# A change to a kernel

A Trainium2 kernel in raw Bass. Each change is traced through the code before it is run; then its result is given, and at the end why.

## The inputs

From the reference program:

~~~python
D_MODEL = 1024
BATCH = 1
SEQ = 256
DEPTH = 1
PLE_DIM = 256
D_FF = 2816
MLA_HEADS = 8
MLA_NOPE = 64
MLA_ROPE = 32
MLA_QK = MLA_NOPE + MLA_ROPE
MLA_V = 64
MLA_Q_RANK = 256
MLA_KV_RANK = 128
ROPE_THETA = 10000.0
DIFF_HEADS = 4
DIFF_QK = 64
DIFF_V = 2 * DIFF_QK
MIX_WIDTH = MLA_HEADS * MLA_V + DIFF_HEADS * DIFF_V
IN_SIZES = (MLA_Q_RANK, MLA_KV_RANK, MLA_ROPE,
            DIFF_HEADS * 2 * DIFF_QK, DIFF_HEADS * 2 * DIFF_QK, DIFF_HEADS * DIFF_V)
N_IN = sum(IN_SIZES)
IN_OFFSETS = [int(v) for v in np.cumsum(IN_SIZES)[:-1]]
Q_BLOCK = 128
EPS = 1e-6
DEPTH_2 = 2
N_EVEN = (DEPTH_2 + 1) // 2
N_ODD = DEPTH_2 // 2
HG_HEADS = 4
HG_DK = 128
HG_DV = 128
HG_WIDTH = HG_HEADS * HG_DK
HG_CHUNK = 32
CV_CH = D_MODEL - HG_HEADS * HG_DV
CV_K = 31
IN_COLS = 4 * HG_WIDTH + 2 * CV_CH
POOL_WINDOWS = (2, 4, 8, 16)
POOL_GROUPS = len(POOL_WINDOWS)
POOL_CH = D_MODEL // POOL_GROUPS
MEM_LEN = 256
XA_HEADS = 4
XA_DH = D_MODEL // XA_HEADS
LN_EPS = 1e-5
RMS_EPS = 1e-6
def setup_inputs(seed=0):
    out = dict(first_inputs(seed))
    for name, value in second_inputs(seed + 1).items():
        if name != "x":
            out[name + "_2"] = value
    return out
def setup_inputs(seed=0):
    import zlib
    import numpy as np
    out = dict(_drawn_inputs(seed))
    spreads = {}
    factors = {'g_ffn1': 5.415,
     'g_mix': 3.133,
     'g_q_lat': 8.0,
     'g_kv_lat': 8.0,
     'g_mla_q': 8.0,
     'g_mla_k': 8.0,
     'g_diff_q': 6.005,
     'g_diff_k': 6.309,
     'g_diff_sub': 5.774,
     'g_ffn2': 7.943,
     'g_ple_in': 8.0,
     'b_ple_gate': 8.0,
     'g_ple_out': 6.263,
     'lb_param_2': 6.795,
     'mem_ln_g_2': 8.0,
     'mem_ln_b_2': 5.492,
     'hg_norm_g_2': 8.0,
     'cv_b_2': 64.0,
     'cv_ln_g_2': 64.0,
     'cv_ln_b_2': 64.0,
     'pool_scale_2': 8.0}
    for name, (base, spread) in spreads.items():
        noise = np.random.default_rng([zlib.crc32(name.encode()), seed]).standard_normal(out[name].shape)
        drawn = base * np.exp(spread * noise) if base else spread * noise
        out[name] = __import__('jax').numpy.asarray(drawn.astype(out[name].dtype))
    for name, factor in factors.items():
        out[name] = (out[name] * factor).astype(out[name].dtype)
    return out
~~~

## The kernel

This version passes the check below. Parts that the changes do not touch are left out, as marked.

~~~python
import math
from contextlib import ExitStack
import numpy as np
import concourse.bass as bass
from concourse import mybir
F32 = mybir.dt.float32
F32R = mybir.dt.float32r
I32 = mybir.dt.int32
ALU = mybir.AluOpType
ACT = mybir.ActivationFunctionType
AX_X = mybir.AxisListType.X
P = 128
S = 256
D = 1024
DC = D // P
D_FF = 2816
FJ = D_FF // P
Q_RANK, KV_RANK = 256, 128
MLA_HEADS, NOPE, ROPE, MLA_V = 8, 64, 32, 64
DIFF_HEADS, DIFF_QK, DIFF_V = 4, 64, 128
HG_HEADS, HG_CHUNK = 4, 32
NCHUNK = S // HG_CHUNK
CV_CH, CV_K = 512, 31
CC = CV_CH // P
POOL_WINDOWS = (2, 4, 8, 16)
XA_HEADS = 4
ALPHA = 4 ** 0.25
LN_EPS, RMS_EPS = 1e-5, 1e-6
LAMBDA_INIT = 0.8 - 0.6 * math.exp(0.0)
SCALE_MLA = (NOPE + ROPE) ** -0.5
SCALE_DIFF = DIFF_QK ** -0.5
SCALE_XA = (D // XA_HEADS) ** -0.5
BIG = 3e38
MAGIC = float(0x5F3759DF)
TILES = 8
BLK = TILES * P
RAW = 6
RING = 3
FFN_BLOCKS = 3 * FJ
WARM = 22
LAYOUT = [("ffn1", FFN_BLOCKS), ("w_in", 16), ("mem0a", 2), ("kup", 1), ("vup", 1), ("mem0b", 1), ("qup", 2), ("mem0c", 13),
# ... lines 42 to 45 left out
FIRST = {}
COUNT = dict(LAYOUT)
NB = 0
# ... lines 49 to 51 left out
PRM = {}
NPRM = 0
# ... lines 54 to 59 left out
CST = {}
NCST = 0
# ... lines 62 to 68 left out
    def put(name, a):
        c[:a.shape[0], CST[name]:CST[name] + a.shape[1]] = a
# ... lines 71 to 102 left out
def build(nc, xT, memT, pT, prm_d, cst_d, w_d, out):
    with ExitStack() as ctx:
        def sb(name, shape, dt=F32):
            return ctx.enter_context(nc.sbuf_tensor(name, shape, dt))
        def sem(name):
            return ctx.enter_context(nc.semaphore(name))
        PB = [ctx.enter_context(nc.psum_tensor(f"bank{i}", [P, 512], F32)) for i in range(8)]
# ... lines 110 to 113 left out
        SX = S + 2
# ... lines 115 to 125 left out
        rstd = sb("rstd", [P, S])
        mu = sb("mu", [P, S])
        rlat = sb("rlat", [P, 512])
        rv = sb("rv", [P, 512])
        stat_sum = rv[:, :]
        rt = sb("rt", [P, 512])
        rows = sb("rows", [32, 512])
        small = sb("small", [P, 192])
        ARENA = 12544
# ... lines 135 to 146 left out
        wsum = [small[:, 184 + 4 * k:188 + 4 * k] for k in range(2)]
        def col(name, k=0, n=1, rows=P):
            return prm[0:rows, PRM[name] + k:PRM[name] + k + n]
        def const(name, a, n, rows=P):
            return cst[0:rows, CST[name] + a:CST[name] + a + n]
        ident = const("ident", 0, P)
        causal = const("causal", 0, P)
        def rows_of(name, h, rows=P):
            return const(name, 30 - 2 * h, 32, rows)
        def spread(h, n=P):
            return const("spread", h * P, n, 32)
        def region(at, *shape):
            n = 1
            for k in shape:
                n *= k
            v = arena[:, at:at + n]
            assert at + n <= ARENA
            if len(shape) == 2:
                v = v.rearrange("p (a b) -> p a b", b=shape[1])
            if len(shape) == 3:
                v = v.rearrange("p (a b c) -> p a b c", b=shape[1], c=shape[2])
            return v, at + n
# ... lines 169 to 190 left out
        UB = S + CV_K - 1
        NG = HG_HEADS * NCHUNK
        ub, at = region(0, CC, UB)
        conv, at = region(at, CC, S)
        ag, at = region(at, CC, S)
        s0 = at
        logf, at = region(at, HG_HEADS, S)
        eb, _ = region(s0, HG_HEADS, S)
        sc, _ = region(s0, 2, 512)
        s1 = at
        bsum, at = region(at, HG_HEADS, S)
        go_on, at = region(at, HG_HEADS, S)
        ho_sq_buf, _ = region(s1, HG_HEADS, S)
        s2 = at
        hk, at = region(at, HG_HEADS, S)
        hq, at = region(at, HG_HEADS, S)
        hv, at = region(at, 2, 512)
        s3 = at
        kt, at = region(at, HG_HEADS, S)
        kend_t, _ = region(s3, 2, 512)
        sig_g, at = region(at, HG_HEADS, S)
        hg, at = region(at, HG_HEADS, S)
        ho = ag
        conv_sig_buf = hq
        state = [xs[:, 4 * k:4 * k + 4, 1, :].rearrange("p c (n v) -> p c n v", v=P) for k in range(2)]
        def state_of(h, n):
            return state[h % 2][:, n // 2, n % 2, :]
        xq = q_mla
        WPAD = max(POOL_WINDOWS)
        win = []
        at = 0
        for _ in range(8):
            buf, at = region(at, 2, WPAD + S)
            win.append(buf)
        pool_p, at = region(at, DC, S)
        def sems(names):
            return [sem(n) for n in names.split()]
        x_in = [sem(f"x_in{k}") for k in range(2)]
# ... lines 229 to 249 left out
        e_plus, e_last, e_minus, e_end, qt_ready, kend_dif, kt_ready, kend = sems(
            "e_plus e_last e_minus e_end qt_ready kend_dif kt_ready kend")
        sc_ps, sc_ready, kend_ps, kend_tr, ds_ps, st_ready, ho_ps, ho_sq, ho_stat, ho_rows, ho_bc = sems(
            "sc_ps sc_ready kend_ps kend_tr ds_ps st_ready ho_ps ho_sq ho_stat ho_rows ho_bc")
        g_sig, g_silu, hy_f, hy_hi, hy_lo = sems("g_sig g_silu hy_f hy_hi hy_lo")
        conv_done, conv_sq, conv_stat, conv_t, conv_ln, cy_f, cy_hi, cy_lo = sems(
            "conv_done conv_sq conv_stat conv_t conv_ln cy_f cy_hi cy_lo")
        xq_evac, xo_hi, xo_lo, ln_ready, gb_hi, gb_lo, pool_chain, xn_pool, pool_ready, pool_hi, pool_lo = sems(
            "xq_evac xo_hi xo_lo ln_ready gb_hi gb_lo pool_chain xn_pool pool_ready pool_hi pool_lo")
        RES = {v: 8 * (v - 1) for v in range(1, 11)}
        NORMED = [0, 1, 2, 3, 5, 6, 7, 8, 9, 10]
        SQ = {v: 8 * k for k, v in enumerate(NORMED)}
        STAT = {v: k + 1 for k, v in enumerate(NORMED)}
        FILL = {v: 8 * k for k, v in enumerate([0, 1, 2, 3, 4, 5, 6, 8, 9])}
        SUM = {v: 6 * k for k, v in enumerate([2, 5, 6, 9])}
        LNQ = {v: k for k, v in enumerate([5, 6, 8, 9])}
        TR = {5: 0, 8: 8, 10: 16}
        XN = {5: 0, 7: 8, 8: 16, 10: 24}
        LN_COL = {5: 0, 6: 16, 7: 32, 8: 8, 9: 24, 10: 40}
        STAT_BANK = {0: 0, 1: 6, 2: 0, 3: 6, 5: 0, 6: 0, 7: 4, 8: 0, 9: 0, 10: 6}
        FREE = {1: FIRST["w_in"], "mix": FIRST["mem0a"], 2: FIRST["ffn2"], 3: FIRST["ple_proj"], 4: FIRST["mem1a"],
                "hy": FIRST["mem1b"], 5: FIRST["xa_q0"], "xo0": FIRST["xa_o0"], 6: FIRST["ffn3"], "pool": FIRST["mem1c"],
                8: FIRST["xa_q1"], "xo1": FIRST["xa_o1"], 9: FIRST["ffn4"]}
        POOL_BLOCKS = [(FIRST["w_in"], FIRST["ffn2"] + RING), (FIRST["ple_proj"], FIRST["ffn3"] + RING),
                       (FIRST["mem1c"], FIRST["ffn4"] + RING)]
        def pool_made(b):
            return sum(min(max(b - first, 0), end - first) for first, end in POOL_BLOCKS)
        def by_pool(b):
            return any(first <= b < end for first, end in POOL_BLOCKS)
        HEADS = [("diff", h, 0) for h in range(DIFF_HEADS)] + [("mla", h, 0) for h in range(MLA_HEADS)]
        NH = len(HEADS)
        XA = [[("xa", h, l) for h in range(XA_HEADS)] for l in range(2)]
        KV_FILL = (0, 1, 2, 3, 4, 8, 11)
        KV_FREE = 16 - len(KV_FILL)
        UP_BANK = (4, 5, 2, 3)
        PP_BANK = (4, 5, 7, 0)
        XQ_BANK = (6, 7, 4, 5, 6, 7, 6, 7)
        BC_BANK = (0, 1, 4, 5)
        def half(bank, k):
            return PB[bank][:, (k % 2) * S:(k % 2) * S + S]
        def bc(ap, n):
            return ap.rearrange("p (o s) -> p o s", o=1).broadcast_to([ap.shape[0], n, ap.shape[1]])
        def out_bank(n):
            return 4 + (n + 2) % 4
        def flat(ap):
            return ap.rearrange("p a b -> p (a b)")
# ... lines 296 to 318 left out
        def _(pool):
            def part_lo(b, i=0):
                pool.wait_ge(hi_ready, b + 1 + RAW * i)
                nc.gpsimd.tensor_tensor(w_lo[:, b % RING, :], w_raw[:, b % RAW, :], w_hi[:, b % RING, :].bitcast(F32),
                                        ALU.subtract).then_inc(lo_pool, 1)
            def normed(v):
# ... lines 325 to 327 left out
                for c in range(0, DC, 2):
                    w = xs[:, c:c + 2, 0, :]
                    nc.gpsimd.tensor_tensor(w, w, bc(rstd[:], 2), ALU.mult).then_inc(pool_chain, 1)
                    pool.wait_ge(pool_chain, 8 * k + c + 1)
                    nc.gpsimd.tensor_tensor(w, w, bc(mu[:], 2), ALU.add).then_inc(pool_chain, 1)
                    pool.wait_ge(pool_chain, 8 * k + c + 2)
                    for j in (c, c + 1):
# ... lines 335 to 351 left out
        def _(act):
            act.dma_start(prm[:], prm_d).then_inc(prm_in, 16)
            nb = [0]
            def part_hi(b, i=0):
                act.wait_ge(raw_in[b % RAW], 16 * (b // RAW + 1) + 16 * i)
                if b >= RING:
                    act.wait_ge(block_done, b - RING + 1 + RAW * i)
                nc.scalar.activation(w_hi[:, b % RING, :], w_raw[:, b % RAW, :], ACT.Copy).then_inc(hi_ready, 1)
            def behind(b, i=0):
                if b + RING < NB:
                    part_hi(b + RING, i)
            def blk():
                behind(nb[0])
                nb[0] += 1
                return nb[0] - 1
            def done(b, i=0):
                act.wait_ge(block_done, b + 1 + RAW * i)
            def square(v, c):
                act.wait_ge(res_ready, RES[v] + c + 1)
                nc.scalar.activation(xs[:, c, 1, :], xs[:, c, 0, :], ACT.Square).then_inc(sq_ready, 1)
            def rms_hi(v, g, c):
                if c == 0 and v:
                    act.wait_ge(block_done, FREE[v])
                nc.scalar.activation(x_hi[:, c, :], xs[:, c, 0, :], ACT.Copy, scale=col(g, c)).then_inc(xh_ready, 1)
            def ln_gain(v, c):
                act.wait_ge(t_ready, TR[v] + c + 1)
                at = LN_COL[v] + c
                g, h = (col("ln_g", at), col("ln_b", at)) if v == 10 else (ln_ga[:, at:at + 1], ln_ba[:, at:at + 1])
                nc.scalar.activation(xs[:, c, 0, :], xs[:, c, 0, :], ACT.Identity, scale=g, bias=h).then_inc(xn_ready, 1)
            def ln_hi(v):
                act.wait_ge(block_done, FREE[v])
                for k, name in enumerate(("ln_g", "ln_b")):
                    nc.scalar.activation(xw_hi[:, :, S + k:S + k + 1], col(name, LN_COL[v], DC).rearrange("p (c o) -> p c o", o=1),
                                         ACT.Copy).then_inc(gb_hi, 1)
                for c in range(DC):
                    nc.scalar.activation(x_hi[:, c, :], xs[:, c, 0, :], ACT.Copy, scale=col("ln_g", LN_COL[v] + c)).then_inc(xh_ready, 1)
            def ffn(f, b0):
                def sig(j, b, par, i=0):
                    act.wait_ge(ffn_z, FJ * f + j + 1 + 2 * i)
                    nc.scalar.activation(sig_buf[:, par, :], z_buf[:, par, :], ACT.Sigmoid).then_inc(ffn_sig, 1)
                def hidden_hi(j, par, i=0):
                    act.wait_ge(ffn_h, FJ * f + j + 1 + 2 * i)
                    nc.scalar.activation(h_hi[:, par, :], u_buf[:, par, :], ACT.Copy).then_inc(ffn_hh, 1)
                def step(j, b, par, i=0):
                    behind(b, i)
                    behind(b + 1, i)
                    sig(j, b + 1, par, i)
                    behind(b + 2, i)
                    hidden_hi(j, par, i)
# ... lines 401 to 409 left out
            def mem_blocks(l, lo, hi):
                for m in range(lo, hi):
                    b = blk()
                    if m < DC:
                        done(b)
                        nc.scalar.activation(k_mem[l][:, m, :], half(6 + m % 2, 0), ACT.Copy).then_inc(mem_evac, 1)
                    elif m % 2:
                        c = (m - DC) // 2
                        done(b)
                        nc.scalar.activation(v_mem[l][:, :, c * S:(c + 1) * S],
                                             PB[6 + c % 2][:, :].rearrange("p (t n) -> p t n", n=S),
                                             ACT.Copy).then_inc(mem_evac, 1)
# ... lines 422 to 435 left out
            def turned(n):
                act.wait_ge(t_ps, n + 1)
                nc.scalar.activation(flat(pt_buf[:, n % 2, :, :]), PB[2 + n % 2][:, :], ACT.Copy).then_inc(t_copy, 1)
# ... lines 439 to 617 left out
            for t in range(2):
                act.wait_ge(kend_ps, t + 1)
                nc.scalar.activation(kend_t[:, t, :], PB[2 + t][:, :], ACT.Copy).then_inc(kend_tr, 1)
            def gate_sigmoid(h):
                done(blk())
                nc.scalar.activation(sig_g[:, h, :], half(6 + h % 2, h // 2), ACT.Sigmoid).then_inc(g_sig, 1)
            gate_sigmoid(0)
            for h in range(HG_HEADS):
                if h < HG_HEADS - 1:
                    gate_sigmoid(h + 1)
                else:
                    mem_blocks(1, 2, 3)
                act.wait_ge(ho_ps, h + 1)
                nc.scalar.activation(ho[:, h, :], half(4 + h % 2, 0), ACT.Copy)
                nc.scalar.activation(ho_sq_buf[:, h, :], half(4 + h % 2, 0), ACT.Square).then_inc(ho_sq, 1)
            mem_blocks(1, 3, 4)
            for c in range(CC):
                act.wait_ge(conv_done, c + 1)
                nc.scalar.activation(xs[:, c, 1, :], conv[:, c, :], ACT.Square).then_inc(conv_sq, 1)
            mem_blocks(1, 4, 5)
            mem_blocks(1, 5, 6)
            for c in range(CC):
                act.wait_ge(conv_t, c + 1)
                nc.scalar.activation(conv_sig_buf[:, c, :], conv[:, c, :], ACT.Sigmoid, scale=col("cv_g", c), bias=col("cv_lnb", c))
                nc.scalar.activation(conv[:, c, :], conv[:, c, :], ACT.Identity, scale=col("cv_g", c),
                                     bias=col("cv_lnb", c)).then_inc(conv_ln, 1)
            act.wait_ge(block_done, FREE["hy"])
            for h in range(HG_HEADS):
                act.wait_ge(hy_f, h + 1)
                nc.scalar.activation(x_hi[:, h, :], ho[:, h, :], ACT.Copy).then_inc(hy_hi, 1)
            for c in range(CC):
                act.wait_ge(cy_f, c + 1)
                nc.scalar.activation(x_hi[:, 4 + c, :], conv[:, c, :], ACT.Copy).then_inc(cy_hi, 1)
            mem_blocks(1, 6, 7)
            for c in range(DC):
# ... lines 653 to 681 left out
        def _(dve):
            nb = [0]
            chain = [0]
            def link(ins):
                ins.then_inc(vec_chain, 1)
                chain[0] += 1
                dve.wait_ge(vec_chain, chain[0])
            def mark(ins):
                ins.then_inc(vec_chain, 1)
                chain[0] += 1
            def settle():
                dve.wait_ge(vec_chain, chain[0])
            def part_lo(b, i=0):
                if by_pool(b):
                    return
                dve.wait_ge(hi_ready, b + 1 + RAW * i)
                nc.vector.tensor_tensor(w_lo[:, b % RING, :], w_raw[:, b % RAW, :], w_hi[:, b % RING, :].bitcast(F32),
                                        ALU.subtract).then_inc(lo_ready, 1)
            def behind(b, i=0):
                if b + RING < NB:
                    part_lo(b + RING, i)
            def blk():
                behind(nb[0])
                nb[0] += 1
                return nb[0] - 1
            def done(b, i=0):
                dve.wait_ge(block_done, b + 1 + RAW * i)
            def low(dst, src, hi, signal):
                nc.vector.tensor_tensor(dst, src, hi.bitcast(F32), ALU.subtract).then_inc(signal, 1)
            def low_gain(dst, src, g, hi, signal):
                nc.vector.scalar_tensor_tensor(dst, src, g, hi.bitcast(F32), ALU.mult, ALU.subtract).then_inc(signal, 1)
            def rsqrt(y, v):
                rsqrt_guess(y, v)
                return rsqrt_steps(y, v, 3)
            def rsqrt_guess(y, v):
                t = rt[0:y.shape[0], 0:y.shape[1]]
                link(nc.vector.tensor_scalar(t.bitcast(I32), v.bitcast(I32), 1, None, ALU.logical_shift_right))
                link(nc.vector.tensor_scalar(y.bitcast(I32), t.bitcast(I32), -1.0, MAGIC, ALU.mult, ALU.add))
            def rsqrt_steps(y, v, steps):
                t = rt[0:y.shape[0], 0:y.shape[1]]
                for k in range(steps):
                    link(nc.vector.tensor_tensor(t, y, y, ALU.mult))
                    link(nc.vector.scalar_tensor_tensor(t, t, -0.5, v, ALU.mult, ALU.mult))
                    last = nc.vector.scalar_tensor_tensor(y, t, 1.5, y, ALU.add, ALU.mult)
                    if k < steps - 1:
                        link(last)
                return last
            def norm_rows(src, n):
                link(nc.vector.tensor_scalar(rv[0:32, 0:S], src, 1.0 / n, RMS_EPS, ALU.mult, ALU.add))
                return rsqrt(rows[:, 0:S], rv[0:32, 0:S])
            def rms_stat(v):
                dve.wait_ge(stat_ready, STAT[v])
                link(nc.vector.tensor_scalar(rv[:, 0:S], PB[STAT_BANK[v]][:, 0:S], 1.0 / D, RMS_EPS, ALU.mult, ALU.add))
                rsqrt(rstd[:], rv[:, 0:S]).then_inc(rstd_ready, 1)
                dve.wait_ge(rstd_ready, v + 1)
            def rms_lo(v, g, lo=0, hi=DC):
                for c in range(lo, hi):
                    dve.wait_ge(xh_ready, FILL[v] + c + 1)
                    low_gain(x_lo[:, c, :], xs[:, c, 0, :], col(g, c), x_hi[:, c, :], xl_ready)
            def ln_stat(bank, n, r, m):
                link(nc.vector.tensor_scalar(m, PB[bank][:, 0:S], 1.0 / n, None, ALU.mult))
                link(nc.vector.tensor_tensor(rt[:, 0:S], m, m, ALU.mult))
                link(nc.vector.scalar_tensor_tensor(rv[:, 0:S], PB[bank][:, S:2 * S], 1.0 / n, rt[:, 0:S], ALU.mult,
                                                    ALU.subtract))
                link(nc.vector.tensor_scalar(rv[:, 0:S], rv[:, 0:S], 0.0, LN_EPS, ALU.max, ALU.add))
                link(rsqrt(r, rv[:, 0:S]))
                return nc.vector.scalar_tensor_tensor(m, m, -1.0, r, ALU.mult, ALU.mult)
            def centre(view, c, r, m, signal):
                w = view[:, c:c + 2, :]
                link(nc.vector.tensor_tensor(w, w, bc(r, 2), ALU.mult))
                for k in range(2):
                    nc.vector.tensor_tensor(view[:, c + k, :], view[:, c + k, :], m, ALU.add).then_inc(signal, 1)
            def ln_operand(v):
                for k, name in enumerate(("ln_g", "ln_b")):
                    dve.wait_ge(gb_hi, 2 * LNQ[v] + k + 1)
                    low(xw_lo[:, :, S + k:S + k + 1], col(name, LN_COL[v], DC).rearrange("p (c o) -> p c o", o=1),
                        xw_hi[:, :, S + k:S + k + 1], gb_lo)
                for c in range(DC):
                    dve.wait_ge(xh_ready, FILL[v] + c + 1)
                    low_gain(x_lo[:, c, :], xs[:, c, 0, :], col("ln_g", LN_COL[v] + c), x_hi[:, c, :], xl_ready)
                dve.wait_ge(stat_ready, STAT[v])
                ln_stat(STAT_BANK[v], D, rstd[:], mu[:]).then_inc(ln_ready, 1)
                dve.wait_ge(ln_ready, LNQ[v] + 1)
            def update(c, src, alpha=1.0, scale_y=None):
                x = xs[:, c, 0, :]
                if scale_y is None:
                    ins = nc.vector.scalar_tensor_tensor(x, x, alpha, src, ALU.mult, ALU.add)
                else:
                    ins = nc.vector.scalar_tensor_tensor(x, src, scale_y, x, ALU.mult, ALU.add)
                ins.then_inc(res_ready, 1)
            def add_up(v, c):
                if not 1 <= c <= 6:
                    return
                dve.wait_ge(sq_ready, SQ[v] + c + 1)
                part = [xs[:, k, 1, :] if v == 2 else flat(xs[:, k, :, :]) for k in range(DC)]
                acc = stat_sum[:, 0:part[0].shape[1]]
                if c > 1:
                    dve.wait_ge(sum_ready, SUM[v] + c - 1)
                nc.vector.tensor_tensor(acc, part[0] if c == 1 else acc, part[c], ALU.add).then_inc(sum_ready, 1)
            def ffn(f, b0):
                def front(j, b, par, i=0):
# ... lines 783 to 785 left out
                    if f < 2:
                        nc.vector.tensor_tensor(z, gate_ps[:, 0:S], rstd[:], ALU.mult).then_inc(ffn_z, 1)
                        nc.vector.tensor_tensor(u, up_ps[:, 0:S], rstd[:], ALU.mult).then_inc(ffn_u, 1)
                        return
                    n, w = 2 * (FJ * (f - 2) + j) + 4 * i, wsum[par]
                    nc.vector.tensor_copy(w[:, 0:2], gate_ps[:, S:SX]).then_inc(ffn_w, 1)
                    nc.vector.tensor_copy(w[:, 2:4], up_ps[:, S:SX]).then_inc(ffn_w, 1)
                    nc.vector.tensor_tensor(z, gate_ps[:, 0:S], rstd[:], ALU.mult).then_inc(ffn_r, 1)
                    dve.wait_ge(ffn_w, n + 2)
                    nc.vector.tensor_scalar(c_buf[:, 0, :], mu[:], w[:, 0:1], w[:, 1:2], ALU.mult, ALU.add).then_inc(ffn_c, 1)
                    nc.vector.tensor_scalar(c_buf[:, 1, :], mu[:], w[:, 2:3], w[:, 3:4], ALU.mult, ALU.add).then_inc(ffn_c, 1)
                    dve.wait_ge(ffn_r, n + 1)
                    dve.wait_ge(ffn_c, n + 1)
                    nc.vector.tensor_tensor(z, z, c_buf[:, 0, :], ALU.add).then_inc(ffn_z, 1)
                    nc.vector.tensor_tensor(u, up_ps[:, 0:S], rstd[:], ALU.mult).then_inc(ffn_r, 1)
                    dve.wait_ge(ffn_r, n + 2)
                    dve.wait_ge(ffn_c, n + 2)
                    nc.vector.tensor_tensor(u, u, c_buf[:, 1, :], ALU.add).then_inc(ffn_u, 1)
                def back(j, par, i=0):
                    n = FJ * f + j + 1 + 2 * i
                    z, u = z_buf[:, par, :], u_buf[:, par, :]
                    dve.wait_ge(ffn_sig, n)
                    nc.vector.tensor_tensor(z, z, sig_buf[:, par, :], ALU.mult).then_inc(ffn_a, 1)
                    dve.wait_ge(ffn_a, n)
                    dve.wait_ge(ffn_u, n)
                    nc.vector.tensor_tensor(u, u, z, ALU.mult).then_inc(ffn_h, 1)
                def rest(j, par, i=0):
                    dve.wait_ge(ffn_hh, FJ * f + j + 1 + 2 * i)
                    low(h_lo[:, par, :], u_buf[:, par, :], h_hi[:, par, :], ffn_hl)
                def step(j, b, par, i=0):
                    behind(b, i)
                    behind(b + 1, i)
                    front(j, b + 1, par, i)
                    back(j, par, i)
                    behind(b + 2, i)
                    rest(j, par, i)
# ... lines 822 to 849 left out
            def mem_blocks(lo, hi):
                for m in range(lo, hi):
                    blk()
# ... lines 853 to 888 left out
            def head_lo(n, head):
                kind, h, l = head
                o = PB[4 + n % 2]
                if kind == "mla":
                    r = slice(MLA_V * (h % 2), MLA_V * (h % 2) + MLA_V)
                    dve.wait_ge(mla_hi, h + 1)
                    low(x_lo[r, h // 2, :], o[r, 0:S], x_hi[r, h // 2, :], mla_lo)
                elif kind == "xa":
                    dve.wait_ge(xo_hi, XA_HEADS * l + h + 1)
                    low(x_lo[:, 2 * h:2 * h + 2, :], o[:, :].rearrange("p (c s) -> p c s", s=S), x_hi[:, 2 * h:2 * h + 2, :],
                        xo_lo)
# ... lines 900 to 953 left out
            for n in range(16):
                b = blk()
                if n < 12:
                    done(b)
                    dst = lat[:, n, :] if n < 4 else dq[:, n - 4, :] if n < 8 else dk[:, n - 8, :]
                    nc.vector.tensor_tensor(dst, half(4 + n % 4, 0), rstd[:], ALU.mult).then_inc(win_evac, 1)
                if n < 2:
                    dve.wait_ge(lat_hi, n + 1)
# ... lines 962 to 966 left out
                if n == 7:
# ... lines 968 to 972 left out
                    dve.wait_ge(lat_sq, 3)
                    nc.vector.tensor_tensor(lat[:, 2, :], lat[:, 2, :], rlat[:, S:2 * S], ALU.mult).then_inc(kvn_ready, 1)
                if n == 10:
                    dve.wait_ge(mem_stat, 1)
# ... lines 977 to 995 left out
            dve.wait_ge(diff_stat, 1)
            norm_rows(PB[3][0:32, 0:S], DIFF_QK).then_inc(diff_rows, 1)
            dve.wait_ge(lam_exp, 1)
            link(nc.vector.tensor_tensor(neg_lam, lam_e[:, 1:2], lam_e[:, 0:1], ALU.subtract))
# ... lines 1000 to 1012 left out
            for k in range(2):
                done(blk())
                for h in range(4 * k, 4 * k + 4):
                    nc.vector.tensor_tensor(q_mla[:, h, :], half(UP_BANK[h // 2], h), rlat[:, 0:S], ALU.mult).then_inc(qup_evac, 1)
            mem_blocks(3, 4)
            for i in range(2 * DIFF_HEADS):
# ... lines 1019 to 1023 left out
            link(nc.vector.tensor_scalar(rv[0:32, :], PB[2][0:32, :], const("row_scale", 0, 1, 32), RMS_EPS, ALU.mult, ALU.add))
            rsqrt(rows[:, :], rv[0:32, :]).then_inc(mla_rows, 1)
            mem_blocks(5, 8)
            dve.wait_ge(kr_bc, 1)
# ... lines 1028 to 1042 left out
            for i in range(NH + 3):
# ... lines 1044 to 1057 left out
                if i == 11:
                    rsqrt_steps(rows[:, 0:S], rv[0:32, 0:S], 1).then_inc(do_rows, 1)
                if i == 12:
                    for h in range(DIFF_HEADS):
# ... lines 1062 to 1082 left out
            def embed(c):
                dve.wait_ge(gate_sig, c + 1)
                link(nc.vector.tensor_tensor(gate[:, c, :], gate[:, c, :], pp[:, c, :], ALU.mult))
                nc.vector.tensor_tensor(xs[:, c, 0, :], xs[:, c, 0, :], gate[:, c, :], ALU.add).then_inc(res_ready, 1)
            rms_stat(3)
            for c in range(DC):
                b = blk()
                done(b)
                nc.vector.tensor_tensor(gate[:, c, :], half(4 + c % 4, 0), rstd[:], ALU.mult).then_inc(gate_z, 1)
                if c == 0:
                    dve.wait_ge(pp_stat, 1)
# ... lines 1094 to 1109 left out
            def conv_taps(n):
                for _ in range(min(n, CC * CV_K - sum(taps))):
                    c = [c for c in range(CC) if taps[c] < CV_K and sum(taps) >= comes[c]]
                    c = c[1] if len(c) > 1 and c[0] == last[0] else c[0]
                    k, last[0] = taps[c], c
                    src, w = ub[:, c, k:k + S], col("cv_w", c * CV_K + k)
                    if k == 0:
                        dve.wait_ge(u_ready, c + 1)
                        ins = nc.vector.tensor_scalar(conv[:, c, :], src, w, col("cv_b", c), ALU.mult, ALU.add)
                    else:
                        dve.wait_ge(vec_chain, made[c])
                        ins = nc.vector.scalar_tensor_tensor(conv[:, c, :], src, w, conv[:, c, :], ALU.mult, ALU.add)
                    if k < CV_K - 1:
                        mark(ins)
                        made[c] = chain[0]
                    else:
                        ins.then_inc(conv_done, 1)
                    taps[c] += 1
# ... lines 1128 to 1161 left out
            for t in range(2):
                mark(nc.vector.tensor_scalar(sc[:, t, :], PB[t][:, :], BIG, -BIG, ALU.min, ALU.max))
            settle()
            for t in range(2):
                s = sc[:, t, :].rearrange("p (h q) -> p h q", q=P)
                nc.vector.tensor_tensor(s, s, bc(causal, HG_HEADS), ALU.mult).then_inc(sc_ready, 1)
            conv_taps(6)
            def silu(c):
                dve.wait_ge(g_sig, c + 1)
                nc.vector.tensor_tensor(hg[:, c, :], half(6 + c % 2, c // 2), sig_g[:, c, :], ALU.mult).then_inc(g_silu, 1)
            for h in range(HG_HEADS):
                blk()
# ... lines 1174 to 1176 left out
                    dve.wait_ge(ho_ps, h - 1)
                dve.wait_ge(e_last, 1)
                dve.wait_ge(ds_ps, (NCHUNK - 1) * (h + 1))
                mark(nc.vector.tensor_copy(state_of(h, 1), PB[0][:, 0:P]))
                for n in range(1, NCHUNK - 1):
                    settle()
                    ins = nc.vector.scalar_tensor_tensor(state_of(h, n + 1), state_of(h, n),
                                                         decay[:, h * NCHUNK + n:h * NCHUNK + n + 1],
                                                         PB[n % 4][:, n // 4 * P:n // 4 * P + P], ALU.mult, ALU.add)
                    if n < NCHUNK - 2:
                        mark(ins)
                ins.then_inc(st_ready, 1)
                conv_taps(3)
            mem_blocks(2, 3)
            conv_taps(CC * CV_K)
            dve.wait_ge(ho_stat, 1)
            norm_rows(PB[0][0:32, 0:S], P).then_inc(ho_rows, 1)
            mem_blocks(3, 4)
            dve.wait_ge(conv_stat, 1)
            link(ln_stat(3, CV_CH, rstd[:], mu[:]))
            mem_blocks(4, 5)
            for c in range(0, CC, 2):
                centre(conv, c, rstd[:], mu[:], conv_t)
            mem_blocks(5, 6)
            dve.wait_ge(g_silu, HG_HEADS)
            for h in range(HG_HEADS):
                dve.wait_ge(ho_bc, h // 2 + 1)
                mark(nc.vector.scalar_tensor_tensor(ho[:, h, :], ho[:, h, :], col("hg_g", h), half(1 - h // 2, h),
                                                    ALU.mult, ALU.mult))
            settle()
            for h in range(HG_HEADS):
                nc.vector.tensor_tensor(ho[:, h, :], ho[:, h, :], hg[:, h, :], ALU.mult).then_inc(hy_f, 1)
            for h in range(HG_HEADS):
                dve.wait_ge(hy_hi, h + 1)
                low(x_lo[:, h, :], ho[:, h, :], x_hi[:, h, :], hy_lo)
            for k in range(CC + 1):
                if k < CC:
                    dve.wait_ge(conv_ln, k + 1)
                    nc.vector.tensor_tensor(conv[:, k, :], conv[:, k, :], conv_sig_buf[:, k, :], ALU.mult).then_inc(cy_f, 1)
                if k:
                    c = k - 1
                    dve.wait_ge(cy_hi, c + 1)
                    low(x_lo[:, 4 + c, :], conv[:, c, :], x_hi[:, 4 + c, :], cy_lo)
            mem_blocks(6, 7)
            for c in range(DC):
                b = blk()
                done(b)
# ... lines 1224 to 1228 left out
            for buf in win:
                mark(nc.vector.memset(buf[:, :, 0:WPAD], 0.0))
            dve.wait_ge(stat_ready, STAT[7])
            link(ln_stat(STAT_BANK[7], D, rstd[:], mu[:]))
            def window_means(g, src):
                w, x2, dst = POOL_WINDOWS[g], xs[:, 2 * g:2 * g + 2, 0, :], pool_p[:, 2 * g:2 * g + 2, :]
                mark(nc.vector.tensor_tensor(dst[:, :, 0:w], src[:, :, WPAD:WPAD + w], bc(const("inv_count", 16 * g, w), 2), ALU.mult))
                mark(nc.vector.scalar_tensor_tensor(dst[:, :, w:], src[:, :, WPAD + w:], 1.0 / w, x2[:, :, w:], ALU.mult,
                                                    ALU.subtract))
                settle()
                nc.vector.tensor_tensor(dst[:, :, 0:w], dst[:, :, 0:w], x2[:, :, 0:w], ALU.subtract).then_inc(pool_ready, 1)
            def pool_low(lo, hi):
                for c in range(lo, hi):
                    dve.wait_ge(pool_hi, c + 1)
                    low_gain(x_lo[:, c, :], pool_p[:, c, :], col("ln_g", LN_COL[7] + c), x_hi[:, c, :], pool_lo)
            for g in range(4):
                x2, (dst, other) = xs[:, 2 * g:2 * g + 2, 0, :], (win[2 * g], win[2 * g + 1])
                link(nc.vector.tensor_tensor(x2, x2, bc(rstd[:], 2), ALU.mult))
                link(nc.vector.tensor_tensor(x2, x2, bc(mu[:], 2), ALU.add))
                mark(nc.vector.tensor_copy(dst[:, :, WPAD:WPAD + 1], x2[:, :, 0:1]))
                link(nc.vector.tensor_tensor(dst[:, :, WPAD + 1:], x2[:, :, 1:], x2[:, :, 0:S - 1], ALU.add))
                settle()
                for k in range(1, g + 1):
                    src, dst, other, d = dst, other, dst, 1 << k
# ... lines 1253 to 1266 left out
            dve.wait_ge(stat_ready, STAT[10])
            link(ln_stat(STAT_BANK[10], D, rstd[:], mu[:]))
            for c in range(0, DC, 2):
                centre(xs[:, :, 0, :], c, rstd[:], mu[:], t_ready)
        @block.tensor
        def _(pe):
            nb = [0]
            def blk():
                nb[0] += 1
                return nb[0] - 1
            def arrived(b, i=0):
                if by_pool(b):
                    pe.wait_ge(lo_pool, pool_made(b + 1))
                else:
                    pe.wait_ge(lo_ready, b + 1 - pool_made(b) + RAW * i)
            def three(out, wh, wl, xh, xl, start=False, stop=False):
                nc.tensor.matmul(out, wh, xh, start=start, stop=False, skip_group_check=True)
                nc.tensor.matmul(out, wh, xl, start=False, stop=False, skip_group_check=True)
                return nc.tensor.matmul(out, wl, xh, start=False, stop=stop, skip_group_check=True)
            def tile(b, n, w=P):
                s = slice(n * P, n * P + w)
                return w_hi[:, b % RING, s], w_lo[:, b % RING, s]
            def chunk(b, out, hi, lo, ready=None, i=0):
                arrived(b, i)
                for k in range(TILES):
                    if ready:
                        ready(k)
                    ins = three(out, *tile(b, k), hi[:, k, :], lo[:, k, :], start=k == 0, stop=k == TILES - 1)
                ins.then_inc(block_done, 1)
            def two_chunks(b, outs, hi, lo, ready, order=range(TILES)):
                arrived(b)
                arrived(b + 1)
                for k in order:
                    ready(k)
                    for w in range(2):
                        ins = three(outs[w], *tile(b + w, k), hi[:, k, :], lo[:, k, :], start=k == order[0], stop=k == order[-1])
                        if k == order[-1]:
                            ins.then_inc(block_done, 1)
            def values(b, bank, part, hi, lo):
                arrived(b)
                for t in range(2):
                    for k in range(4):
                        wh, wl = tile(b, 2 * k, S)
                        xh, xl = (a[:, 4 * part + k, t * P:(t + 1) * P] for a in (hi, lo))
                        ins = three(half(bank, t), xh, xl, wh, wl, start=part == 0 and t == 0 and k == 0,
                                    stop=part == 1 and k == 3)
                ins.then_inc(block_done, 1)
            def stat_rms(v, lo=0, hi=DC):
                for c in range(lo, hi):
                    stat_chunk(v, c, S)
            def stat_chunk(v, c, n):
                pe.wait_ge(sq_ready, SQ[v] + c + 1)
                src = xs[:, c, 1, :] if n == S else flat(xs[:, c, :, :])
                ins = nc.tensor.matmul(PB[STAT_BANK[v]][:, 0:n], ones, src, start=c == 0, stop=c == DC - 1)
                if c == DC - 1:
                    ins.then_inc(stat_ready, 1)
            def operand(v):
                def ready(k):
                    if k == 0 and v in LNQ:
                        pe.wait_ge(gb_lo, 2 * LNQ[v] + 2)
                    pe.wait_ge(xl_ready, FILL[v] + k + 1)
                return ready
            def ffn(f, b0, v):
                width, xin_hi, xin_lo = (S, x_hi, x_lo) if f < 2 else (SX, xw_hi, xw_lo)
                def pair(b, par, ready=None, i=0):
                    outs = PB[4 + 2 * par][:, 0:width], PB[5 + 2 * par][:, 0:width]
                    if ready:
                        two_chunks(b, outs, xin_hi, xin_lo, ready)
                    else:
                        chunk(b, outs[0], xin_hi, xin_lo, None, i)
                        chunk(b + 1, outs[1], xin_hi, xin_lo, None, i)
                def down(j, b, par, i=0, first=False, last=False):
                    arrived(b, i)
                    pe.wait_ge(ffn_hl, FJ * f + j + 1 + 2 * i)
                    for n in range(DC):
                        ins = three(half(n // 2, n), *tile(b, n), h_hi[:, par, :], h_lo[:, par, :],
                                    start=first and n % 2 == 0, stop=last)
                        if last and n in (1, 3, 5):
                            ins.then_inc(y_ready, 1)
                    ins.then_inc(block_done, 1)
                if f == 0:
                    ready = operand(v)
                    def halves(k):
                        if k == 4:
                            stat_rms(0, 0, 4)
                        ready(k)
# ... lines 1353 to 1368 left out
            def mem_blocks(l, lo, hi):
                for m in range(lo, hi):
                    b = blk()
                    o = m if m < DC else DC + (m - DC) // 2
                    if o >= 2:
                        pe.wait_ge(mem_evac, 12 * l + o - 1)
                    if m < DC:
                        chunk(b, half(6 + m % 2, 0), m_hi, m_lo,
                              (lambda k: pe.wait_ge(mem_lo, k + 1)) if l == 0 and m == 0 else None)
                    else:
                        values(b, 6 + o % 2, m % 2, m_hi, m_lo)
# ... lines 1380 to 1403 left out
            def turn(n):
                pe.wait_ge(s_prob, n + 1)
                if n >= 2:
                    pe.wait_ge(t_copy, n - 1)
                for k in range(2):
                    for t in range(2):
                        ins = nc.tensor.transpose(PB[2 + n % 2][:, k * S + t * P:k * S + (t + 1) * P],
                                                  e_buf[:, 2 * (n % 2), t, k * P:(k + 1) * P], ident)
                ins.then_inc(t_ps, 1)
            def weighted(n, head):
# ... lines 1414 to 1438 left out
                ins.then_inc(o_ps, 1)
            def row_sums(dst, name, h, src, start, stop):
                return nc.tensor.matmul(dst, rows_of(name, h, src.shape[0]), src, start=start, stop=stop)
            def projection(v, ready, order=range(DC)):
# ... lines 1443 to 1484 left out
            pe.wait_ge(res_ready, RES[1] + DC)
            nc.tensor.matmul(PB[3][:, 0:2], ones, lam_p, start=True, stop=True).then_inc(lam_ps, 1)
            for n in range(16):
                b = blk()
# ... lines 1489 to 1565 left out
            for h in range(MLA_HEADS):
                row_sums(PB[2][0:32, S:2 * S], "rows_half", h, sq_k[0:NOPE, h, :], h == 0, False)
            row_sums(PB[2][0:32, S:2 * S], "rows_rope", 8, kr_sq, False, True).then_inc(mla_stat, 1)
            mem_blocks(0, 5, 8)
            pe.wait_ge(mla_rows, 1)
            nc.tensor.matmul(half(3, 0), spread(8), rows[:, S:2 * S], start=True, stop=True).then_inc(kr_bc, 1)
            for h in range(MLA_HEADS):
                if h % 2 == 0:
# ... lines 1574 to 1577 left out
            pe.wait_ge(kr_n, 1)
            nc.tensor.matmul(half(3, 1), const("fold", 0, P), lat[:, 3, :], start=True, stop=True).then_inc(kr_fold, 1)
            mem_blocks(0, 8, KV_FREE)
            for h in range(MLA_HEADS):
# ... lines 1582 to 1617 left out
            def mixed(k):
                if k < 4:
                    pe.wait_ge(mla_lo, 2 * k + 2)
                else:
                    pe.wait_ge(do_lo, k - 3)
# ... lines 1623 to 1677 left out
            for t in range(2):
                s = slice(t * P, (t + 1) * P)
                for h in range(HG_HEADS):
                    ins = nc.tensor.matmul(PB[t][:, h * P:(h + 1) * P], kt[:, h, s], hq[:, h, s], start=True, stop=True)
            ins.then_inc(sc_ps, 1)
            pe.wait_ge(kend, 1)
# ... lines 1684 to 1687 left out
            def output_gate(h):
                if h >= 2:
                    pe.wait_ge(g_silu, h - 1)
                chunk(blk(), half(6 + h % 2, h // 2), x_hi, x_lo)
            pe.wait_ge(v_copy, 2)
            output_gate(0)
            for h in range(HG_HEADS):
# ... lines 1695 to 1698 left out
                for n in range(NCHUNK - 1):
                    r, t = slice(n % 4 * HG_CHUNK, (n % 4 + 1) * HG_CHUNK), n // 4
                    nc.tensor.matmul(PB[n % 4][:, t * P:(t + 1) * P], kend_t[r, t, h * P:(h + 1) * P],
                                     hv[r, t, h * P:(h + 1) * P], start=True, stop=True).then_inc(ds_ps, 1)
                if h < HG_HEADS - 1:
                    output_gate(h + 1)
                else:
                    pe.wait_ge(g_silu, h)
                    mem_blocks(1, 2, 3)
                pe.wait_ge(st_ready, h + 1)
                if h >= 2:
                    pe.wait_ge(ho_sq, h - 1)
                o = PB[4 + h % 2]
                for t in range(2):
                    nc.tensor.matmul(o[:, t * P:(t + 1) * P], hv[:, t, h * P:(h + 1) * P], sc[:, t, h * P:(h + 1) * P],
                                     start=t == 0, stop=False, skip_group_check=True)
                for n in range(1, NCHUNK):
                    s = slice(n * HG_CHUNK, (n + 1) * HG_CHUNK)
                    ins = nc.tensor.matmul(o[:, s], state_of(h, n), hq[:, h, s], start=False, stop=True, skip_group_check=True)
                ins.then_inc(ho_ps, 1)
            pe.wait_ge(g_silu, HG_HEADS)
            mem_blocks(1, 3, 4)
            for h in range(HG_HEADS):
                pe.wait_ge(ho_sq, h + 1)
                ins = row_sums(PB[0][0:32, 0:S], "rows_all", h, ho_sq_buf[:, h, :], h == 0, h == HG_HEADS - 1)
            ins.then_inc(ho_stat, 1)
            for c in range(CC):
                pe.wait_ge(conv_done, c + 1)
                nc.tensor.matmul(half(3, 0), ones, conv[:, c, :], start=c == 0, stop=c == CC - 1)
            for c in range(CC):
                pe.wait_ge(conv_sq, c + 1)
                ins = nc.tensor.matmul(half(3, 1), ones, xs[:, c, 1, :], start=c == 0, stop=c == CC - 1)
            ins.then_inc(conv_stat, 1)
            mem_blocks(1, 4, 5)
            pe.wait_ge(ho_rows, 1)
            for h in range(HG_HEADS):
                ins = nc.tensor.matmul(half(1 - h // 2, h), spread(h), rows[:, 0:S], start=True, stop=True)
                if h % 2:
                    ins.then_inc(ho_bc, 1)
            mem_blocks(1, 5, 7)
            pe.wait_ge(mem_evac, 19)
            projection(5, lambda k: pe.wait_ge(hy_lo, k + 1) if k < 4 else pe.wait_ge(cy_lo, k - 3))
            memory_attention(0)
            ffn(2, FIRST["ffn3"], 6)
            for c in range(DC):
                stat_chunk(7, c, 2 * S)
            mem_blocks(1, 7, 16)
            for g in range(2):
                b = blk()
                arrived(b)
                if g == 1:
                    pe.wait_ge(mem_evac, 24)
# ... lines 1751 to 1762 left out
def columns(w):
    k, n = w.shape[0] // P, w.shape[1] // P
    return w.reshape(k, P, n, P).transpose(2, 1, 0, 3).reshape(n, P, k * P)
def row_values(w):
    n = w.shape[1] // S
    return w.reshape(2, 4, P, n, S).transpose(3, 0, 2, 1, 4).reshape(2 * n, P, 4 * S)
def ffn_blocks(gate, up, down):
    g, u, d = columns(gate), columns(up), down.reshape(FJ, P, D)
    blocks = [g[0], u[0]]
    for j in range(1, FJ):
        blocks += [g[j], u[j], d[j - 1]]
    return np.stack(blocks + [d[FJ - 1]])
def rope_swapped(a):
    h = ROPE // 2
    return np.concatenate([a[..., h:], a[..., :h]], -1)
# ... lines 1778 to 1817 left out
def small_parameters(x):
    prm = np.zeros((P, NPRM), np.float32)
    def put(name, a, k=0):
        a = a.reshape(-1, P).T if a.size >= P else a.reshape(-1, 1)
        prm[:a.shape[0], PRM[name] + k:PRM[name] + k + a.shape[1]] = a
# ... lines 1823 to 1831 left out
    for name in ("g_diff_q", "g_diff_k"):
        put(name, np.tile(x[name][0], 2))
# ... lines 1834 to 1841 left out
def features_first(a, chunks):
    return np.ascontiguousarray(a.reshape(S, chunks, P).transpose(2, 1, 0))
def kernel(**inputs):
# ... lines 1845 to 1850 left out
    args = [nc.dram_tensor(f"{name}_d", a.shape, mybir.dt.from_np(a.dtype), kind="ExternalInput").ap() for name, a in arrays.items()]
    out = nc.dram_tensor("out_d", (P, DC, S), F32, kind="ExternalOutput").ap()
# ... lines 1853 to 1857 left out
~~~

## The check

Each version is built for the chip and then run in the instruction-level simulator with its race detector on. The run must end, and the outputs must be finite and agree with the reference within bounds. A version can fail by a data race, a semaphore race, a deadlock, NaN or inf, wrong values, a read of memory that it has not written, or a refusal by the build. The simulator fills memory that was never written with NaN and refuses most reads of bytes that still belong to an earlier tile. The race detector takes semaphore waits and drains, with what follows from them, as order. Queue order serves between TensorE's matmuls and transposes, except in the row-tile case below; on another engine it does not order a compute instruction's write after an earlier compute instruction's read, whatever the distance. It also counts as data races, when nothing orders them, two engines on one PSUM bank and 32-partition quadrant, reads included; two matmuls from different row tiles of one tiling mode into one bank and quadrant; and two Pool instructions in which different Q7 cores both read or both write the same 16 partitions, the cores being counted from each operand's start partition. A wait on an engine's compute instruction covers its earlier compute instructions. Most reads of SBUF or PSUM bytes last written under another tensor's name are refused, padding included.

## Change 1, to the kernel above

~~~diff
--- before.py
+++ after.py
@@ -210,6 +210,7 @@
         kend_t, _ = region(s3, 2, 512)
         sig_g, at = region(at, HG_HEADS, S)
         hg, at = region(at, HG_HEADS, S)
+        ho_r = rlat[0:32, S:2 * S]
         ho = ag
         conv_sig_buf = hq
         state = [xs[:, 4 * k:4 * k + 4, 1, :].rearrange("p c (n v) -> p c n v", v=P) for k in range(2)]
@@ -630,11 +631,10 @@
                 act.wait_ge(ho_ps, h + 1)
                 nc.scalar.activation(ho[:, h, :], half(4 + h % 2, 0), ACT.Copy)
                 nc.scalar.activation(ho_sq_buf[:, h, :], half(4 + h % 2, 0), ACT.Square).then_inc(ho_sq, 1)
-            mem_blocks(1, 3, 4)
             for c in range(CC):
                 act.wait_ge(conv_done, c + 1)
                 nc.scalar.activation(xs[:, c, 1, :], conv[:, c, :], ACT.Square).then_inc(conv_sq, 1)
-            mem_blocks(1, 4, 5)
+            mem_blocks(1, 3, 5)
             mem_blocks(1, 5, 6)
             for c in range(CC):
                 act.wait_ge(conv_t, c + 1)
@@ -739,13 +739,15 @@
                     dve.wait_ge(xh_ready, FILL[v] + c + 1)
                     low_gain(x_lo[:, c, :], xs[:, c, 0, :], col(g, c), x_hi[:, c, :], xl_ready)
             def ln_stat(bank, n, r, m):
+                ln_sums(bank, n, m)
+                link(rsqrt(r, rv[:, 0:S]))
+                return nc.vector.scalar_tensor_tensor(m, m, -1.0, r, ALU.mult, ALU.mult)
+            def ln_sums(bank, n, m):
                 link(nc.vector.tensor_scalar(m, PB[bank][:, 0:S], 1.0 / n, None, ALU.mult))
                 link(nc.vector.tensor_tensor(rt[:, 0:S], m, m, ALU.mult))
                 link(nc.vector.scalar_tensor_tensor(rv[:, 0:S], PB[bank][:, S:2 * S], 1.0 / n, rt[:, 0:S], ALU.mult,
                                                     ALU.subtract))
                 link(nc.vector.tensor_scalar(rv[:, 0:S], rv[:, 0:S], 0.0, LN_EPS, ALU.max, ALU.add))
-                link(rsqrt(r, rv[:, 0:S]))
-                return nc.vector.scalar_tensor_tensor(m, m, -1.0, r, ALU.mult, ALU.mult)
             def centre(view, c, r, m, signal):
                 w = view[:, c:c + 2, :]
                 link(nc.vector.tensor_tensor(w, w, bc(r, 2), ALU.mult))
@@ -1189,23 +1191,26 @@
                 conv_taps(3)
             mem_blocks(2, 3)
             conv_taps(CC * CV_K)
-            dve.wait_ge(ho_stat, 1)
-            norm_rows(PB[0][0:32, 0:S], P).then_inc(ho_rows, 1)
-            mem_blocks(3, 4)
-            dve.wait_ge(conv_stat, 1)
-            link(ln_stat(3, CV_CH, rstd[:], mu[:]))
-            mem_blocks(4, 5)
-            for c in range(0, CC, 2):
-                centre(conv, c, rstd[:], mu[:], conv_t)
-            mem_blocks(5, 6)
+            link(nc.vector.memset(rv[:, S:2 * S], 1.0))
             dve.wait_ge(g_silu, HG_HEADS)
             for h in range(HG_HEADS):
+                dve.wait_ge(ho_sq, h + 1)
+                mark(nc.vector.tensor_tensor(ho[:, h, :], ho[:, h, :], hg[:, h, :], ALU.mult))
+            mem_blocks(3, 5)
+            dve.wait_ge(conv_stat, 1)
+            ln_sums(3, CV_CH, mu[:])
+            dve.wait_ge(ho_stat, 1)
+            link(nc.vector.tensor_scalar(rv[0:32, S:2 * S], PB[0][0:32, 0:S], 1.0 / P, RMS_EPS, ALU.mult, ALU.add))
+            rsqrt(rlat[:], rv[:]).then_inc(ho_rows, 1)
+            dve.wait_ge(ho_rows, 1)
+            link(nc.vector.scalar_tensor_tensor(mu[:], mu[:], -1.0, rlat[:, 0:S], ALU.mult, ALU.mult))
+            for c in range(0, CC, 2):
+                centre(conv, c, rlat[:, 0:S], mu[:], conv_t)
+            mem_blocks(5, 6)
+            for h in range(HG_HEADS):
                 dve.wait_ge(ho_bc, h // 2 + 1)
-                mark(nc.vector.scalar_tensor_tensor(ho[:, h, :], ho[:, h, :], col("hg_g", h), half(1 - h // 2, h),
-                                                    ALU.mult, ALU.mult))
-            settle()
-            for h in range(HG_HEADS):
-                nc.vector.tensor_tensor(ho[:, h, :], ho[:, h, :], hg[:, h, :], ALU.mult).then_inc(hy_f, 1)
+                nc.vector.scalar_tensor_tensor(ho[:, h, :], ho[:, h, :], col("hg_g", h), half(1 - h // 2, h),
+                                               ALU.mult, ALU.mult).then_inc(hy_f, 1)
             for h in range(HG_HEADS):
                 dve.wait_ge(hy_hi, h + 1)
                 low(x_lo[:, h, :], ho[:, h, :], x_hi[:, h, :], hy_lo)
@@ -1716,12 +1721,6 @@
                     s = slice(n * HG_CHUNK, (n + 1) * HG_CHUNK)
                     ins = nc.tensor.matmul(o[:, s], state_of(h, n), hq[:, h, s], start=False, stop=True, skip_group_check=True)
                 ins.then_inc(ho_ps, 1)
-            pe.wait_ge(g_silu, HG_HEADS)
-            mem_blocks(1, 3, 4)
-            for h in range(HG_HEADS):
-                pe.wait_ge(ho_sq, h + 1)
-                ins = row_sums(PB[0][0:32, 0:S], "rows_all", h, ho_sq_buf[:, h, :], h == 0, h == HG_HEADS - 1)
-            ins.then_inc(ho_stat, 1)
             for c in range(CC):
                 pe.wait_ge(conv_done, c + 1)
                 nc.tensor.matmul(half(3, 0), ones, conv[:, c, :], start=c == 0, stop=c == CC - 1)
@@ -1729,10 +1728,15 @@
                 pe.wait_ge(conv_sq, c + 1)
                 ins = nc.tensor.matmul(half(3, 1), ones, xs[:, c, 1, :], start=c == 0, stop=c == CC - 1)
             ins.then_inc(conv_stat, 1)
-            mem_blocks(1, 4, 5)
+            for h in range(HG_HEADS):
+                pe.wait_ge(ho_sq, h + 1)
+                ins = row_sums(PB[0][0:32, 0:S], "rows_all", h, ho_sq_buf[:, h, :], h == 0, h == HG_HEADS - 1)
+            ins.then_inc(ho_stat, 1)
+            pe.wait_ge(g_silu, HG_HEADS)
+            mem_blocks(1, 3, 5)
             pe.wait_ge(ho_rows, 1)
             for h in range(HG_HEADS):
-                ins = nc.tensor.matmul(half(1 - h // 2, h), spread(h), rows[:, 0:S], start=True, stop=True)
+                ins = nc.tensor.matmul(half(1 - h // 2, h), spread(h), ho_r, start=True, stop=True)
                 if h % 2:
                     ins.then_inc(ho_bc, 1)
             mem_blocks(1, 5, 7)
~~~

### Trace

1. Hunks in order.
 - New view `ho_r = rlat[0:32, S:2 * S]`.
 - ACT: `mem_blocks(1, 3, 4)` moves behind the `conv_sq` loop and joins block 4 as `mem_blocks(1, 3, 5)`.
 - DVE: `ln_stat` is split; `ln_sums` takes its first four instructions.
 - DVE tail: a memset of `rv[:, S:2 * S]`; `ho *= hg` moved early behind `ho_sq`; one 512-wide `rsqrt(rlat[:], rv[:])` that signals `ho_rows`; `centre` uses `rlat[:, 0:S]`; `hy_f` now comes from the final gain multiply.
 - PE: the `ho_stat` row sums move behind the conv statistics; `g_silu` 4 and mem block 3 move behind both; the spread matmuls read `ho_r` instead of `rows`.

2. Does the `ln_stat` split alter other callers? It runs `ln_sums`, then the same linked `rsqrt`, and returns the same final instruction. All four instructions in `ln_sums` are linked, so `rv[:, 0:S]` is complete on return. `ln_sums` is defined after `ln_stat` but before any call. Nothing changes for them.

3. Block order and deadlock, ACT against PE. After `ho_ps` 4, PE runs the conv statistics (`conv_done` 1..4, `conv_sq` 1..4), the row sums (`ho_sq` 1..4), `g_silu` 4, then mem 3 and 4. ACT gives `ho_sq` 4, then `conv_sq` 1..4, then mem 3 and 4, each with `done(b)`. Neither asks the other for mem 3 before the conv statistics.
 Could PE lack weights for blocks 3 or 4? `behind` makes block b+3 when ACT visits b, so mem 3 and 4 come from the visits to gates 2 and 3, both before `ho_ps` 4. Mem 5 comes from the visit to mem 2, and mem 6 from mem 3; PE reaches 5 and 6 only later. Pool's low parts follow `hi_ready`. No cycle here.

4. DVE side. `conv_taps(CC * CV_K)` finishes all taps and so gives `conv_done` 4. The next waits are `g_silu` 4 and `ho_sq` 1..4. `ho_sq` 4 needs `ho_ps` 4, which needs `st_ready` 4 (given in the head loop) and mem block 2, which ACT and PE reach without these DVE lines. The call of `silu` sits in the left-out lines of the head loop; nothing printed after the loop calls it, and PE's own `g_silu` 4 wait before mem 3 was already ahead of the `ho_rows` wait, so the four silus precede this tail. Then `conv_stat` and `ho_stat` come from PE work that wants nothing further from DVE. PE's wait `ho_rows` 1 follows mem 4 and is met by `rsqrt`. No wait points back.

5. PE mem block counts: m=3 waits `mem_evac` 14, m=4 waits 15, m=5 waits 16, m=6 waits 17. Bank `6 + m % 2`: m=3 uses bank 7, where gate 3 was read by `silu(3)`; `pe.wait_ge(g_silu, HG_HEADS)` still stands directly before it. m=4 uses bank 6, evacuated for m=2 at count 15. The removed wait before the row sums guarded only banks 6 and 7, whereas the row sums write bank 0.

6. Banks 0 and 3. The row sums write `PB[0][0:32, 0:S]`; the last DVE reads of bank 0 are state updates covered by `st_ready` 4, which PE waited on. DVE reads bank 3 in `ln_sums` after `conv_stat`, while PE may write bank 0: different banks. DVE then reads bank 0 after `ho_stat`; PE is in banks 6 and 7 until `ho_rows`, which DVE raises after that linked read. Spread heads 0,1 go to bank 1 and heads 2,3 to bank 0. DVE reads bank 1 at `ho_bc` 1, during bank 0 writes, and bank 0 only at `ho_bc` 2. Under the Trainium skill's PSUM page two engines collide on one bank and quadrant; no such pair remains unordered.

7. `xs[:, c, 1, :]` for `conv_sq` overlaps `state[0]` (heads 0 and 2). ACT has waited for `ho_ps` 4, which covers the PE reads of head 2's state. `conv` is overwritten by `centre` only after `conv_stat`, whose PE instruction follows the reads of `conv` and waited for ACT's squares. Both close.

8. `ho` early. ACT copies head h to `ho`, then squares it out of PSUM into `ho_sq_buf`; `ho_sq` h+1 covers the copy before it. So the statistics still use ungated values. The in-place multiply by `hg` has `g_silu` 4 behind it. The four are marked only, with no `settle()`. Is the later read of `ho` ordered? The first `link` in `ln_sums` waits for `chain[0]`, which counts those marks; DVE passes it long before the gain multiply. ACT reads `ho` at `hy_f` h+1, now given by the gain multiply, and `low` waits `hy_hi`. Four increments as before, heads in order.

9. `rv` upper half. Memset to 1.0 on all 128 partitions, linked; then `rv[0:32, S:2 * S]` gets the mean plus epsilon, linked. `ln_sums` fills `rv[:, 0:S]`. So all of `rv` is finite and positive before the 512-wide rsqrt; partitions 32..127 hold 1.0. Scratch `t` is `rt[0:128, 0:512]`, exactly its size, wholly written by the shift first. An aliasing question: `stat_sum` is `rv`. `add_up` for v=2 uses 256 columns, far earlier; v=5 starts after this tail, so nothing live is destroyed.

10. `rlat`. It is a plain F32 buffer [128, 512], the dtype `rows` had, so the matmul has 32 contracted partitions and 256 columns as before. Its printed earlier uses are DVE reads in the first layer, with many linked waits between. `rsqrt` writes every element before `ho_rows`. The last step is not linked, so does the next DVE instruction read a stale `rlat`? The Trainium skill's VectorE page warns that the DRAIN does not make that safe; `dve.wait_ge(ho_rows, 1)` closes it, as the only increment is that last step. PE waits the same.

11. `mu` becomes `-mean * rlat`, linked, before `centre`, which links its product and signals `conv_t` four times. `rstd` is no longer written here, and its only printed reader from this spot was that `centre`; later layers compute their own first. The product `ho * hg * gain * bc` is the old formula reordered, with 1/P and RMS_EPS as `norm_rows` had. Values agree to rounding.

12. `memory_attention` and `projection` are partly left out; any rewrite of `rlat` there follows the `ho_bc` signals through `hy_f` and `hy_lo`.

13. Weighing: no fault found. The riskiest new access is the shared `rlat`, read by PE as `ho_r` and by DVE as the conv factor; `ho_rows` orders both. The reordered waits have no cycle. The forecast is a pass.

Verdict before the run: it passes the check (chance of passing: 92 in 100).

### Result

The version passed the check.

## Why change 1 passed

A near version deadlocked:

~~~text
DeadlockException: Deadlock detected!
simulate(): machine quiescent with 48 timeline(s) still parked — deadlock:
  core 0 I-10065: parked on SemWait { wait: SyncWait { sync_type: semaphore, id: 117, ant_name: Some("block_done"), wait_mode: sem_ge_reg, wait_value: None, wait_reg: Some("SP_tmp_98") }, receive_overhead_ns: 0 }
  core 0 I-1229: parked on SemWait { wait: SyncWait { sync_type: semaphore, id: 117, ant_name: Some("block_done"), wait_mode: sem_ge_imm, wait_value: Some(214), wait_reg: None }, receive_overhead_ns: 8 }
[cut]
~~~

From that version to this one:

~~~diff
--- before.py
+++ after.py
@@ -632,9 +632,8 @@
                 nc.scalar.activation(ho[:, h, :], half(4 + h % 2, 0), ACT.Copy)
                 nc.scalar.activation(ho_sq_buf[:, h, :], half(4 + h % 2, 0), ACT.Square).then_inc(ho_sq, 1)
-            mem_blocks(1, 3, 4)
             for c in range(CC):
                 act.wait_ge(conv_done, c + 1)
                 nc.scalar.activation(xs[:, c, 1, :], conv[:, c, :], ACT.Square).then_inc(conv_sq, 1)
-            mem_blocks(1, 4, 5)
+            mem_blocks(1, 3, 5)
             mem_blocks(1, 5, 6)
             for c in range(CC):
~~~

The place where this could most easily break is the order of mem block 3 against the convolution statistics. PE now runs the statistics first, `pe.wait_ge(conv_sq, c + 1)` in its loop, then the row sums, and only then `mem_blocks(1, 3, 5)`. ACT must therefore give all four `conv_sq` before it waits on mem block 3. This version does so: its `conv_sq` loop stands ahead of `mem_blocks(1, 3, 5)`.

The near version kept `mem_blocks(1, 3, 4)` before that loop. Its `blk()` calls `part_hi` for the block three ahead, which waits for `block_done` of mem block 3, and `done(b)` asks for the same count. PE can raise that count only after `conv_sq`, which ACT gives only after the wait: a cycle.

The message shows two waits parked on `block_done`, one for 214. That the 214 wait is ACT's is likely; the cut message names no engine. The parked wait with `SP_tmp_98` is likely the weight stream, held up behind it.

The deciding rule comes from the code: each engine follows its own stream, so a wait must not stand ahead of the signal its producer needs.

On a chip. No chip run of this version is shown, and a pass in the simulator leaves that open.

The trace in hindsight. The forecast was right. Step 3 decided it: "ACT gives `ho_sq` 4, then `conv_sq` 1..4, then mem 3 and 4", against PE's statistics before mem 3. It checked the very order the near version had wrong, and its weight look-ahead recounts correctly, since the blocks three after gates 2 and 3 are mem 3 and 4. The `mem_evac` counts 14 to 17 in step 5 also hold. Step 4 infers the place of the `silu` calls from left-out lines, and step 12 rests on partly left-out functions; the pass settles both for the simulator.

To carry over. When work on one engine moves ahead of a block whose completion another engine awaits, list both engines' waits and signals in order, and check that the second engine gives every signal the moved work needs before it waits on that block, weight look-ahead included.
